# A change to a kernel

A Trainium2 kernel in raw Bass for eight cores. Each change is traced through the code before it is run; then its result is given, and at the end why.

## The inputs

From the reference program:

~~~python
D_MODEL = 1024
BATCH = 1
SEQ = 1024
DEPTH = 1
N_HEADS_A = 16
N_KV_A = 2
HEAD_DIM_A = 64
GROUP_A = N_HEADS_A // N_KV_A
CMP_BLOCK = 32
CMP_STRIDE = 16
CMP_HIDDEN = 128
SEL_BLOCK = 64
SEL_TOPK = 16
WINDOW = 512
Q_BLOCK = 128
N_HEADS_R = 4
KEY_DIM_R = 128
VAL_DIM_R = 256
RET_CHUNK = 128
D_FF = ((8 * D_MODEL + 767) // 768) * 256
ROPE_THETA = 10000.0
EPS = 1e-6
NEG = -1e30
BIG = 1e9
W_Q_A = N_HEADS_A * HEAD_DIM_A
W_KV_A = 3 * 2 * N_KV_A * HEAD_DIM_A
W_G_A = 3 * N_HEADS_A
W_Q_R = N_HEADS_R * KEY_DIM_R
W_K_R = N_HEADS_R * KEY_DIM_R
W_V_R = N_HEADS_R * VAL_DIM_R
W_G_R = N_HEADS_R * VAL_DIM_R
W_MERGE = 2 * D_MODEL
IN_WIDTHS = (W_Q_A, W_KV_A, W_G_A, W_Q_R, W_K_R, W_V_R, W_G_R, W_MERGE)
IN_SPLITS = tuple(int(v) for v in np.cumsum(IN_WIDTHS)[:-1])
N_IN = sum(IN_WIDTHS)
kernel_name = "nsa_retention_gated_hybrid_block"
_drawn_inputs = setup_inputs
def setup_inputs(seed: int = 0) -> dict:
    key = jax.random.key(seed)
    ks = jax.random.split(key, 20)
    f32 = jnp.float32
    L = DEPTH
    nrm = lambda k, shape, s: jax.random.normal(k, shape, f32) * s
    gain = lambda k: 1.0 + 0.1 * jax.random.normal(k, (L, D_MODEL), f32)
    cmp_in = CMP_BLOCK * HEAD_DIM_A
    return {
        "x": jax.random.normal(ks[0], (BATCH, SEQ, D_MODEL), f32),
        "g_pre_mix": gain(ks[1]),
        "w_in": nrm(ks[2], (L, D_MODEL, N_IN), D_MODEL ** -0.5),
        "cmp_pos_k": nrm(ks[3], (L, CMP_BLOCK, HEAD_DIM_A), 0.1),
        "cmp_w1_k": nrm(ks[4], (L, cmp_in, CMP_HIDDEN), cmp_in ** -0.5),
        "cmp_w2_k": nrm(ks[5], (L, CMP_HIDDEN, HEAD_DIM_A), CMP_HIDDEN ** -0.5),
        "cmp_pos_v": nrm(ks[6], (L, CMP_BLOCK, HEAD_DIM_A), 0.1),
        "cmp_w1_v": nrm(ks[7], (L, cmp_in, CMP_HIDDEN), cmp_in ** -0.5),
        "cmp_w2_v": nrm(ks[8], (L, CMP_HIDDEN, HEAD_DIM_A), CMP_HIDDEN ** -0.5),
        "w_branch_a": nrm(ks[9], (L, N_HEADS_A * HEAD_DIM_A, D_MODEL), (N_HEADS_A * HEAD_DIM_A) ** -0.5),
        "w_branch_b": nrm(ks[10], (L, N_HEADS_R * VAL_DIM_R, D_MODEL), (N_HEADS_R * VAL_DIM_R) ** -0.5),
        "w_out": nrm(ks[11], (L, D_MODEL, D_MODEL), D_MODEL ** -0.5),
        "g_post_mix": gain(ks[12]),
        "g_pre_ffn": gain(ks[13]),
        "w_ffn_gate": nrm(ks[14], (L, D_MODEL, D_FF), D_MODEL ** -0.5),
        "w_ffn_up": nrm(ks[15], (L, D_MODEL, D_FF), D_MODEL ** -0.5),
        "w_ffn_down": nrm(ks[16], (L, D_FF, D_MODEL), D_FF ** -0.5),
        "g_post_ffn": gain(ks[17]),
    }
def setup_inputs(seed=0):
    import zlib
    import numpy as np
    out = dict(_drawn_inputs(seed))
    spreads = {}
    factors = {'cmp_pos_k': 8.0}
    for name, (base, spread) in spreads.items():
        noise = np.random.default_rng([zlib.crc32(name.encode()), seed]).standard_normal(out[name].shape)
        drawn = base * np.exp(spread * noise) if base else spread * noise
        out[name] = __import__('jax').numpy.asarray(drawn.astype(out[name].dtype))
    for name, factor in factors.items():
        out[name] = (out[name] * factor).astype(out[name].dtype)
    return out
~~~

## The kernel

This version passes the check below. Parts that the changes do not touch are left out, as marked.

~~~python
from contextlib import ExitStack
import concourse.bass as bass
from concourse import mybir
F32 = mybir.dt.float32
FR = mybir.dt.float32r
ALU = mybir.AluOpType
ACT = mybir.ActivationFunctionType
AX = mybir.AxisListType
P = 128
CORES = 8
S = 1024
D = 1024
KC = D // P
CH = S // P
OWN = CH - 1
WIN0 = OWN - 4
NWIN = CH - WIN0
HALF = 512
DH = 64
KV = 2
HEADS = 16
# ... lines 22 to 27 left out
ATT_SCALE = DH ** -0.5
# ... lines 29 to 31 left out
FILLERS = ("gate",) * 2 + ("merge",) * 4 + ("b",) * 2
# ... lines 33 to 56 left out
N_MASK = 2 * P + DH
C_W2K, C_W2V = C_MASK + N_MASK, C_MASK + N_MASK + P
C_POS = C_W2V + DH
# ... lines 60 to 62 left out
def layer(nc, xt_d, x_d, w_d, const_d, rope_d, pad_d, gain_d, out_d):
    with ExitStack() as ctx:
        def sem(name):
            return ctx.enter_context(nc.semaphore(name))
        def tile(scope, name, shape, dt=F32):
            return scope.enter_context(nc.sbuf_tensor(name, [P, *shape], dt))
        def weight_slots(scope, name, n):
# ... lines 70 to 72 left out
            return [(raw[:, i, :], lo[:, i, :], hi[:, i, :]) for lo in [tile(scope, f"w_lo_{name}", [n, BLOCK], FR)]
                    for hi in [tile(scope, f"w_hi_{name}", [n, BLOCK], FR)] for i in range(n)]
        slots = weight_slots(ctx, "ring", 4)
        const = tile(ctx, "const_table", [N_CONST])
# ... lines 77 to 82 stand in the diff
        ident = const[:, C_ID:C_ID + P]
        scb = ExitStack()
        G = tile(scb, "ret_state_pre", [KC, RH * P])
# ... lines 86 to 88 left out
        wsel, ysum = tile(sck, "sel_weight_T", [2, P]), tile(sck, "att_y_parts", [2 * P])
# ... lines 90 to 95 left out
        wrows = tile(scv, "win_kv_rows", [2, NWIN, P])
# ... lines 97 to 101 left out
        xr = tile(sc1, "x_rows", [2, D])
        xsh = tile(sc1, "x_rows_hi", [D], FR)
        xsl = tile(sc1, "x_rows_lo", [D], FR)
# ... lines 105 to 121 left out
        klw = tile(sc2, "win_k_lo_pad", [KV, NWIN * P], FR)
        kch = tile(sc2, "cmp_k_hi", [KV, DH], FR)
        kcl = tile(sc2, "cmp_k_lo", [KV, DH], FR)
        maskr = tile(sc2, "masks_r", [N_MASK], FR)
        identr = tile(sc2, "ident_r", [P], FR)
        gates = tile(sc2, "gates", [3 * HEADS])
# ... lines 128 to 130 left out
        qrow = tile(sc2b, "q_rows", [D])
        qt = tile(sc2b, "q_rope_part", [HALF])
# ... lines 133 to 143 left out
        sc3 = ExitStack()
        q2 = tile(sc3, "q_hi_lo", [HEADS, P], FR)
        q1 = tile(sc3, "q_hi_one", [4, P], FR)
        Pw = tile(sc3, "probs_win_cmp", [3, NWIN * P + DH])
# ... lines 148 to 156 stand in the diff
        sco = ExitStack()
        vS = tile(sco, "sel_v_hi_lo", [CH, KV, P], FR)
        vW = tile(sco, "win_v_hi_lo", [NWIN, KV, P], FR)
# ... lines 160 to 163 left out
        glog = tile(scg, "ret_gate", [D])
# ... lines 165 to 168 left out
        gain = tile(sc4, "gain_rows", [3, D])
        tile(sc4, "left_free", [768])
        tile(sc4, "gates_and_branches_in_place", [4 * D])
        slots += weight_slots(sc4, "last", 2)
        sc4a = ExitStack()
        tb = tile(sc4a, "branch_b_gated", [D])
        mix = tile(sc4a, "mix", [D])
# ... lines 176 to 180 left out
        xown = tile(sc4, "x_own", [D])
        xg = tile(sc4, "x_own_gained", [D])
# ... lines 183 to 198 left out
        def split_of(b):
            _, lo, hi = slots[SLOT[b]]
# ... lines 201 to 216 left out
        def split_act(act, b):
# ... lines 218 to 220 left out
            nc.scalar.activation(split_of(b)[0], raw_of(b), ACT.Copy).then_inc(block_hi, 1)
        def half_split_act(act, b, half):
# ... lines 223 to 225 left out
            done = nc.scalar.activation(split_of(b)[0][:, at], raw_of(b)[:, at], ACT.Copy)
            if half == 1:
                done.then_inc(block_hi, 1)
# ... lines 229 to 231 left out
        def wait_hi(engine, b):
            if b in DVE_HI:
                engine.wait_ge(block_hi_dve, DVE_HI.index(b) + 1)
            else:
                engine.wait_ge(block_hi, sum(e not in DVE_HI for e in range(b + 1)))
        def split_pool(pool, b):
            wait_hi(pool, b)
            hi, lo = split_of(b)
            nc.gpsimd.tensor_tensor(lo, raw_of(b), hi.bitcast(F32), ALU.subtract).then_inc(block_lo_pool, 1)
        def half_split_pool(pool, b, half):
# ... lines 242 to 244 left out
            hi, lo = split_of(b)
            done = nc.gpsimd.tensor_tensor(lo[:, at], raw_of(b)[:, at], hi[:, at].bitcast(F32), ALU.subtract)
            if half == 1:
                done.then_inc(block_lo_pool, 1)
# ... lines 249 to 253 left out
        def split_dve(dve, b):
            wait_hi(dve, b)
            hi, lo = split_of(b)
            nc.vector.tensor_tensor(lo, raw_of(b), hi.bitcast(F32), ALU.subtract).then_inc(block_lo, 1)
# ... lines 258 to 261 left out
        def project_pe(pe, out, xh, xl, b, n, per, k0=0, k1=KC, wait=True, count=True):
            for k in range(k0, k1):
# ... lines 264 to 268 left out
                hi, lo = split_of(blk)
                at = slice(r * n, (r + 1) * n)
                mm = matmul3(out, xh[:, k, :], xl[:, k, :], hi[:, at], lo[:, at], k == 0, k == KC - 1)
                if count and r == per - 1:
                    mm.then_inc(multiplied, 1)
            return mm
        xt_loaded, xr_loaded = [sem(f"x_T_loaded{i}") for i in range(2)], [sem(f"x_rows_loaded{i}") for i in range(2)]
# ... lines 276 to 281 stand in the diff
        kp_hi, kp_lo, xs_hi, xs_lo = sem("ret_k_hi"), sem("ret_k_lo"), sem("x_rows_hi"), sem("x_rows_lo")
        g_done, g_added = sem("ret_pre_done"), sem("ret_pre_added")
        def x_of(c):
            return (xh0, xl0) if c % 2 == 0 else (xh1, xl1)
        XH, XL = x_of(OWN)
        def key_rows(c):
            return kodd[:] if c % 2 == OWN % 2 else kev[:]
        def state_pe(pe, c):
            pe.wait_ge(kp_lo, c + 1)
            pe.wait_ge(xs_lo, c + 1)
            for f in range(KC):
# ... lines 293 to 295 left out
                at = slice(f * P, (f + 1) * P)
                matmul3(ps[:, 5 + i % 3, :], xsh[:, at], xsl[:, at], kph[:, c % 2, :], kpl[:, c % 2, :],
                        True, True).then_inc(g_done, 1)
        def stage1_pe(pe):
            for c in range(CH):
# ... lines 301 to 304 left out
                if c == 0:
                    project_pe(pe, ps[:, 0, :], xh, xl, B_KV, HALF, 4, 0, 4, count=False)
                    pe.wait_ge(x_lo, x_n(0))
                project_pe(pe, ps[:, c % 2, :], xh, xl, B_KV, HALF, 4, 0 if c else 4, wait=c == 0, count=False).then_inc(kv_done, 1)
                if c >= 2:
                    pe.wait_ge(kr_out, RH * (c - 1))
                project_pe(pe, ps[:, 3 + c % 2, :], xh, xl, B_KR, HALF, 4, wait=c == 0, count=False).then_inc(kr_done, 1)
# ... lines 312 to 322 left out
        def x_hi_act(act, c, first=False):
# ... lines 324 to 329 left out
            nc.scalar.activation(x_of(c)[0][:, k], xt[:, c % 2, k], ACT.Copy).then_inc(x_hi, 1)
# ... lines 331 to 347 left out
        def stage1_act(act):
# ... lines 349 to 361 left out
            for c in range(CH):
# ... lines 363 to 367 left out
                for dst, at in ((vs, 2 * P), (vcr, 3 * P), (rows, 0)):
                    w = 2 * P if dst is rows else P
                    done = nc.scalar.activation(dst[:, c, :], ps[:, c % 2, at:at + w], ACT.Copy, scale=rstd[:, c:c + 1])
                done.then_inc(kv_out, 1)
# ... lines 372 to 379 left out
                for h in range(RH):
                    at = slice(h * P, (h + 1) * P)
                    nc.scalar.activation(key_rows(c)[:, at], ps[:, 3 + c % 2, at], ACT.Copy,
                                         scale=kscale[:, c, h:h + 1]).then_inc(kr_out, 1)
                if c >= WIN0:
                    act.wait_ge(kw_done, c - WIN0 + 1)
                    nc.scalar.activation(wrows[:, :, c - WIN0, :], ps[:, 2, 0:2 * P].rearrange("p (a n) -> p a n", a=2), ACT.Copy,
                                         scale=rstd[:, c:c + 1]).then_inc(kw_out, 1)
# ... lines 388 to 395 left out
        def x_lo_dve(dve, c, first=False):
# ... lines 397 to 399 left out
            nc.vector.tensor_tensor(xl[:, k], xt[:, c % 2, k], xh[:, k].bitcast(F32), ALU.subtract).then_inc(x_lo, 1)
        def x_mean_dve(dve, c):
            col = slice(c, c + 1)
            dve.wait_ge(x_sq, c + 1)
            nc.vector.tensor_scalar(ms[:, col], ss[:, col], 1.0 / D, EPS, ALU.mult, ALU.add).then_inc(x_ms, 1)
        def x_scale_dve(dve, c):
            col = slice(c, c + 1)
            dve.wait_ge(x_rms, c + 1)
            nc.vector.reciprocal(rstd[:, col], rms[:, col]).then_inc(x_rstd, 1)
            dve.wait_ge(x_rstd, c + 1)
            decay = const[:, C_DK + RH * c:C_DK + RH * (c + 1)]
            if c < OWN:
                nc.vector.tensor_scalar(kscale[:, c, :], decay, rstd[:, col], rstd[:, col], ALU.mult, ALU.mult)\
# ... lines 413 to 418 stand in the diff
                dve.wait_ge(g_done, i + 1)
                g = const[:, C_GT + f:C_GT + f + 1]
                if c == 0:
                    nc.vector.tensor_scalar(G[:, f, :], ps[:, 5 + i % 3, :], g, None, ALU.mult).then_inc(g_added, 1)
                else:
                    dve.wait_ge(g_added, i - KC + 1)
                    nc.vector.scalar_tensor_tensor(out=G[:, f, :], in0=ps[:, 5 + i % 3, :], scalar=g, in1=G[:, f, :],
                                                   op0=ALU.mult, op1=ALU.add).then_inc(g_added, 1)
        def keys_lo_dve(dve, c):
            dve.wait_ge(kp_hi, c + 1)
            nc.vector.tensor_tensor(kpl[:, c % 2, :], key_rows(c), kph[:, c % 2, :].bitcast(F32), ALU.subtract).then_inc(kp_lo, 1)
        def rows_lo_dve(dve, c):
            dve.wait_ge(xs_hi, c + 1)
            nc.vector.tensor_tensor(xsl[:], xr[:, c % 2, :], xsh[:].bitcast(F32), ALU.subtract).then_inc(xs_lo, 1)
        def stage1_dve(dve):
            def first_block(at, hi_done, lo_done):
                dve.wait_ge(hi_done, 1)
                hi, lo = split_of(0)
                nc.vector.tensor_tensor(lo[:, at], raw_of(0)[:, at], hi[:, at].bitcast(F32), ALU.subtract).then_inc(lo_done, 1)
            dve.wait_ge(gains_loaded, 16)
            x_lo_dve(dve, 0, first=True)
            first_block(slice(0, BLOCK // 2), first_hi, first_lo)
            x_lo_dve(dve, 0)
            first_block(slice(BLOCK // 2, BLOCK), block_hi, block_lo)
# ... lines 443 to 465 left out
        def rope_pool(pool, x, part, table, heads, half, done):
# ... lines 467 to 471 left out
            tt(p4[:, :, 0, :], x4[:, :, 1, :], of(2), ALU.mult).then_inc(rope_step, 1)
# ... lines 473 to 534 left out
        qa_out, gate_out, qr_out = sem("q_out"), sem("gate_out"), sem("ret_q_out")
# ... lines 536 to 547 left out
        rs_own = rstd[:, OWN:OWN + 1]
# ... lines 549 to 576 left out
        def mlp_pe(pe, t):
# ... lines 578 to 583 left out
            src = (kcs, vcs)[t]
# ... lines 585 to 606 left out
        Q_BANKS, CMP_BANK = (2, 0), 1
# ... lines 608 to 669 left out
        def turned_keys_act(act, i):
            hi, _, at, w = turned_keys(i)
            act.wait_ge(t_done, i + 1)
            for v in range(KV):
                half = slice(64 * v, 64 * v + 64)
                done = nc.scalar.activation(hi[half, v, at], ps[half, t_bank(i), 0:w], ACT.Copy)
            done.then_inc(t_act, 1)
        def turned_keys_dve(dve, i):
            hi, lo, at, w = turned_keys(i)
            dve.wait_ge(t_act, i + 1)
            for v in range(KV):
                half = slice(64 * v, 64 * v + 64)
                done = nc.vector.tensor_tensor(lo[0:64, v, at], ps[half, t_bank(i), 0:w], hi[half, v, at].bitcast(F32),
                                               ALU.subtract)
            done.then_inc(t_dve, 1)
# ... lines 685 to 687 left out
        def turned_cmp_act(act, i):
            dst, at = turned_cmp(i)
            act.wait_ge(t_done, i + 1)
            nc.scalar.activation(dst[0:64, 0, at], ps[0:64, t_bank(i), :], ACT.Copy).then_inc(t_act, 1)
# ... lines 692 to 695 left out
        def state_split_act(act, h):
# ... lines 697 to 700 left out
            nc.scalar.activation(GH[:], G[:, :, h * P:(h + 1) * P], ACT.Copy).then_inc(gs_hi, 1)
        def state_split_dve(dve, h):
            dve.wait_ge(gs_hi, h + 1)
            nc.vector.tensor_tensor(GL[:], G[:, :, h * P:(h + 1) * P], GH[:].bitcast(F32), ALU.subtract).then_inc(gs_lo, 1)
        def value_out_act(act, h):
# ... lines 706 to 708 left out
            nc.scalar.activation(vo[:, h % 2, :], ps[:, vr_bank(h), 0:DV], ACT.Copy, scale=rs_own).then_inc(vo_out, 1)
# ... lines 710 to 712 left out
        def hidden_act(act, t):
            act.wait_ge(cmp_mlp, t + 1)
            nc.scalar.activation(hb[:, t:t + 1], hidden_of(t)[:, 0, NCMP + 1:NCMP + 2], ACT.Copy).then_inc(cmp_hb, 1)
            act.wait_ge(cmp_hb, t + 1)
            nc.scalar.activation(hid[:, t, :].rearrange("p (v n) -> p v n", v=KV), hidden_of(t)[:, :, 0:NCMP], ACT.Gelu_apprx_tanh, bias=hb[:, t:t + 1])\
                .then_inc(cmp_hid, 1)
        def o_out_act(act, h):
            act.wait_ge(o_done, h + 1)
            nc.scalar.activation(ret[:, h, :], ps[:, O_BANKS[h], 0:DV], ACT.Copy).then_inc(o_out, 1)
        def stage2_act(act):
            for b in range(B_QA + 1, B_GATE + 1):
                split_act(act, b)
            turned_keys_act(act, T_KS0)
# ... lines 726 to 735 stand in the diff
            turned_cmp_act(act, T_VC1)
            split_act(act, B_VR)
            act.wait_ge(multiplied, n_mult(B_GATE))
            nc.scalar.activation(gates[:], ps[:, 2, 0:48], ACT.Copy, scale=rs_own).then_inc(gate_out, 1)
# ... lines 740 to 742 left out
            for h in range(RH):
                at = slice(h * P, (h + 1) * P)
                nc.scalar.activation(qrr[:, at], ps[:, 3, at], ACT.Copy, scale=qscale[:, h:h + 1]).then_inc(qr_out, 1)
# ... lines 746 to 749 left out
            nc.scalar.activation(kT[:, 0:256], ps[:, t_bank(T_K), 0:256], ACT.Copy).then_inc(t_act, 1)
# ... lines 751 to 757 left out
            nc.scalar.activation(qdT[:, 0:256], ps[:, t_bank(T_Q), 0:256], ACT.Copy).then_inc(t_act, 1)
# ... lines 759 to 764 left out
            nc.scalar.activation(gates[:], gates[:], ACT.Exp, scale=-1.0).then_inc(g_exp, 1)
# ... lines 766 to 769 left out
            nc.scalar.activation(kch[:, :, 0:NCMP], ps[:, CMP_BANK, 0:KV * NCMP].rearrange("p (v n) -> p v n", v=KV), ACT.Copy)\
                .then_inc(cmp_out, 1)
            nc.scalar.activation(vC[0:NCMP, :, 0:DH], ps[0:NCMP, CMP_BANK, 256:256 + P].rearrange("p (v n) -> p v n", v=KV),
                                 ACT.Copy).then_inc(cmp_out, 1)
# ... lines 774 to 784 left out
        def turned_q_act(act, g):
            act.wait_ge(tq_done, g + 1)
# ... lines 787 to 796 stand in the diff
                src = ps[64 * a:64 * a + 64, Q_BANKS[g], :].rearrange("p (h n) -> p h n", h=4)
                done = nc.vector.tensor_tensor(q2[64:128, 8 * g + a:8 * g + 8:2, :], src,
                                               q2[0:64, 8 * g + a:8 * g + 8:2, :].bitcast(F32), ALU.subtract)
            done.then_inc(q_lo, 1)
# ... lines 801 to 803 left out
        def stage2_dve(dve):
# ... lines 805 to 814 left out
            nc.vector.tensor_scalar(qscale[:], const[:, C_DQ:C_DQ + RH], rs_own, None, ALU.mult).then_inc(q_scale, 1)
# ... lines 816 to 818 left out
            for t, x in enumerate((kcs, vcs)):
                for v in range(KV):
                    done = nc.vector.tensor_copy(x[:, v, S:S + 32:2], const[:, C_POS + 16 * t:C_POS + 16 * (t + 1)])
                done.then_inc(cmp_pos, 1)
# ... lines 823 to 839 left out
            nc.vector.tensor_tensor(im[:], ps[:, INNER_BANK, :], const[:, C_DEC:C_DEC + RH * P], ALU.mult).then_inc(im_out, 1)
# ... lines 841 to 849 left out
            dve.wait_ge(cmp_mlp, 2)
            nc.vector.memset(q1[64:128].bitcast(F32), 0.0).then_inc(q_zero, 1)
# ... lines 852 to 858 stand in the diff
            nc.vector.reciprocal(gates[:], gates[:]).then_inc(g_inv, 1)
            dve.wait_ge(g_inv, 1)
            nc.vector.tensor_scalar(gates[:, 0:48:3], gates[:, 0:48:3], const[:, C_VALID:C_VALID + 1], None, ALU.mult)\
# ... lines 862 to 865 left out
            nc.vector.tensor_tensor(kcl[0:64, :, 0:NCMP], ps[0:64, CMP_BANK, 0:KV * NCMP].rearrange("p (v n) -> p v n", v=KV),
                                    kch[0:64, :, 0:NCMP].bitcast(F32), ALU.subtract).then_inc(cmp_lo, 1)
            nc.vector.tensor_tensor(vC[0:NCMP, :, DH:P], ps[0:NCMP, CMP_BANK, 256:256 + P].rearrange("p (v n) -> p v n", v=KV),
                                    vC[0:NCMP, :, 0:DH].bitcast(F32), ALU.subtract).then_inc(cmp_lo, 1)
# ... lines 870 to 879 left out
        def norm_stats_dve(dve):
# ... lines 881 to 884 left out
            nc.vector.tensor_scalar(lnv[:, 0, :], mv[:, :, 1], EPS, None, ALU.add).then_inc(ln_ve, 1)
        def norm_dve(dve, h):
            if h == 0:
                dve.wait_ge(ln_std, 1)
                nc.vector.reciprocal(lnv[:, 2, :], lnv[:, 1, :]).then_inc(ln_rs, 1)
                dve.wait_ge(ln_rs, 1)
            nc.vector.tensor_scalar(ret[:, h, :], ret[:, h, :], mv[:, h, 0:1], lnv[:, 2, h:h + 1],
                                    ALU.subtract, ALU.mult).then_inc(ret_ln, 1)
        def norm_pool(pool):
# ... lines 894 to 896 left out
            nc.gpsimd.tensor_tensor(flat, flat, glog[:], ALU.mult).then_inc(r_y, 1)
        def stage2_pool(pool):
            split_pool(pool, B_QA + 2)
            pool.wait_ge(qa_out, 1)
            rope_pool(pool, qrow[:, 0:HALF], qt[:], const[:, C_ROPEA:C_ROPEA + 96], 8, 32, q_roped)
            for t, (i, x) in enumerate(((T_KC1, kcs), (T_VC1, vcs))):
# ... lines 903 to 912 left out
            pool.wait_ge(qa_out, 2)
            rope_pool(pool, qrow[:, HALF:D], qt[:], const[:, C_ROPEA:C_ROPEA + 96], 8, 32, q_roped)
# ... lines 915 to 919 left out
            for v in range(KV):
                there, here = slice(64 * (1 - v), 64 * (1 - v) + 64), slice(64 * v, 64 * v + 64)
                for x in (kk, kkw):
                    pool.dma_start(x[there, v, :], x[here, v, :]).then_inc(keys_twice, 16)
            for n, (x, v) in enumerate(((vs[:], vS), (wrows[:, 1], vW))):
                x = x.rearrange("p c (v d) -> p c v d", v=KV)
                nc.gpsimd.tensor_copy(v[:, :, :, 0:DH], x).then_inc(v_hi, 1)
# ... lines 927 to 937 stand in the diff
        q_zero, q_one = sem("q_zeros_set"), sem("q_ones_set")
        BR = {"cmp": 0, "sel": 1, "win": 2}
        GROUPS = [[("sel", kb) for kb in range(4)], [("sel", kb) for kb in range(4, 8)],
                  [("win", kb) for kb in range(4)], [("win", 4), ("cmp", 5)]]
        STEPS = 4 * HEADS
        O_BANK, F_BANK, T_BANK = 6, 7, 4
        def step(s):
            return 2 * (s // 8) + s % 2, s % 8 // 2
        def turned_by(p, part):
            return 8 * (p // 2) + 4 * part + 3 + p % 2
# ... lines 948 to 963 left out
        def scores_pe(pe, p, part):
# ... lines 965 to 972 left out
            if part == 0:
                pe.wait_ge(q_set, p + 1)
            if p >= 1:
                pe.wait_ge(att_exp, 3 * p - 2 if part == 0 else 3 * p)
            if part == 0:
                keys(ps[:, 0, :], kk[:, kv, 0:HALF], klo[:, kv, 0:HALF], [])
                keys(ps[:, 1, :], kk[:, kv, HALF:S], klo[:, kv, HALF:S], [(3 * P, P, diag)]).then_inc(att_s, 1)
            else:
# ... lines 981 to 984 left out
                nc.tensor.matmul(ps[:, 3, P:P + DH], q1[0:64, p % 4, :], kcl[0:64, kv, :], start=False, stop=True)\
                    .then_inc(att_s, 1)
        def probs_pe(pe, s):
            p, g = step(s)
            pe.wait_ge(*((att_exp, 3 * p + 1) if g < 2 else (att_p, p + 1)))
# ... lines 990 to 998 left out
        def pv_pe(pe, u):
            pair, g = divmod(u, 4)
# ... lines 1001 to 1014 left out
        def fill_pe(pe, m0, m1):
            for m in range(m0, m1):
# ... lines 1017 to 1023 left out
                hi, lo = turned[0] if FILLERS[j] == "b" else (XH, XL)
# ... lines 1025 to 1048 left out
        def probs_act(act, s):
# ... lines 1050 to 1054 left out
            if g == 3:
                if s >= 8:
                    act.wait_ge(y_sum, 2 * (s // 8) - 1)
                nc.scalar.activation(wsel[:, s % 2, :], ps[:, T_BANK + s % 2, 2 * P:3 * P], ACT.Copy).then_inc(w_sel, 1)
            nc.scalar.activation(pth[u % 2][:, s % 2, 0:w], ps[:, T_BANK + s % 2, 0:w], ACT.Copy).then_inc(pt_hi, 1)
        def probs_dve(dve, s):
# ... lines 1061 to 1063 left out
            nc.vector.tensor_tensor(ptl[u % 2][:, s % 2, 0:w], ps[:, T_BANK + s % 2, 0:w],
                                    pth[u % 2][:, s % 2, 0:w].bitcast(F32), ALU.subtract).then_inc(pt_lo, 1)
        def two_banks(b):
            return ps[:, b:b + 2, :].rearrange("p a n -> p (a n)")
# ... lines 1068 to 1080 stand in the diff
                exp("win", Pw[:, p % 3, 0:NWIN * P], two_banks(2)[:, 0:NWIN * P])
                exp("cmp", Pw[:, p % 3, NWIN * P:NWIN * P + DH], ps[:, 3, P:P + DH])
        def fill_act(act, j):
            act.wait_ge(multiplied, n_mult(B_FILL + 2 * j + 1))
            if FILLERS[j] == "b":
                dst, scale = ret[:].rearrange("p h e -> p (h e)"), 1.0
            else:
# ... lines 1088 to 1122 stand in the diff
                    if s - 1 == FILLED_AT[j]:
                        fill_act(act, j)
# ... lines 1125 to 1133 stand in the diff
                    nc.scalar.activation(lnv[:, 1, :], lnv[:, 0, :], ACT.Sqrt).then_inc(ln_std, 1)
                    act.wait_ge(fill_out, 2)
                    nc.scalar.activation(glog[:], glog[:], ACT.Silu).then_inc(r_silu, 1)
# ... lines 1137 to 1145 left out
            act.wait_ge(fill_out, N_FILL)
            nc.scalar.activation(mlog[:], mlog[:], ACT.Sigmoid).then_inc(m_sig, 1)
        def max_dve(dve, p, part):
# ... lines 1149 to 1176 stand in the diff
                done = nc.gpsimd.tensor_tensor(x, x, w, ALU.mult)
            done.then_inc(att_p, 1)
        def stage3_pool(pool):
            split_pool(pool, B_FILL + 1)
            for p in range(2):
# ... lines 1182 to 1189 stand in the diff
                    if s in (SPLIT_AT[b], SPLIT_AT[b] + 1):
                        half_split_pool(pool, b, s - SPLIT_AT[b])
        def stage3_dve(dve):
            for s in range(STEPS):
                if s % 2 == 1 and s >= 3 and s - 2 + 8 <= STEPS:
                    weights_dve(dve, *next_part(s - 3))
                probs_dve(dve, s)
                if s % 2 == 0 and s + 8 < STEPS:
                    max_dve(dve, *next_part(s))
# ... lines 1199 to 1212 stand in the diff
                if s in range(2, 2 + RH):
                    stats_dve(dve, s - 2)
                if s == 2 + RH:
                    norm_stats_dve(dve)
# ... lines 1217 to 1224 stand in the diff
        o_gain, o_nrm, x_mid, h_row = sem("o_gained"), sem("o_normed"), sem("x_mid_done"), sem("h_rows")
        sqrt_ready, x_gained = sem("sqrt_ready"), sem("x_own_gained")
        h_sq, h_ms, h_rms, h_rs = sem("h_sq"), sem("h_ms"), sem("h_rms"), sem("h_rstd")
# ... lines 1228 to 1231 left out
        def rows_pe(pe, i, src):
            if i >= 1:
                pe.wait_ge(tr_lo, i)
            for j in range(4):
                mm = nc.tensor.transpose(ps[:, ROW_BANKS[i], j * P:(j + 1) * P],
                                         src[:, (4 * (i % 2) + j) * P:(4 * (i % 2) + j + 1) * P], ident)
# ... lines 1238 to 1242 left out
        TURNED = {"mix": (0, 2), "h": (1, 4)}
        def turned_of(i):
            hi, lo = turned[1 if i >= 4 else 0]
            at = (slice(None), slice(4 * (i % 2), 4 * (i % 2) + 4), slice(None))
            return hi[at], lo[at], ps[:, ROW_BANKS[i], :].rearrange("p (k n) -> p k n", k=4)
        def rows_act(act, i):
            hi, _, bank = turned_of(i)
            act.wait_ge(tr, i + 1)
            nc.scalar.activation(hi, bank, ACT.Copy).then_inc(tr_hi, 1)
        def rows_dve(dve, i):
            hi, lo, bank = turned_of(i)
            dve.wait_ge(tr_hi, i + 1)
            nc.vector.tensor_tensor(lo, bank, hi.bitcast(F32), ALU.subtract).then_inc(tr_lo, 1)
        def rows_project_pe(pe, which, b, bank, half, k0=0, k1=4):
            if which == "att":
                pe.wait_ge(att_y, HEADS // 4 * (half + 1))
                hi, lo = turned[1]
            else:
                pe.wait_ge(tr_lo, TURNED[which][1] + half + 1)
                hi, lo = turned[TURNED[which][0]]
# ... lines 1263 to 1267 left out
        def ffn_down_pe(pe, j):
# ... lines 1269 to 1273 left out
            hi, lo = split_of(b)
# ... lines 1275 to 1289 left out
        def stage4_pe(pe):
            def turn_rows(i, done, src):
                pe.wait_ge(done, i % 2 + 1)
                rows_pe(pe, i, src)
            pe.wait_ge(att_exp, 3 * HEADS)
# ... lines 1295 to 1312 left out
            for j in range(2, FCH):
                if j >= 3:
                    pe.wait_ge(f_hid, j - 2)
                for half in range(2):
                    rows_project_pe(pe, "h", GATE_UP[j][half], gate_up_bank(j), half)
# ... lines 1318 to 1324 left out
        def sq_act(act, src, col, junk, done):
            nc.scalar.activation(junk, src, ACT.Square, accum_out=tot[:, col:col + 1]).then_inc(done, 1)
# ... lines 1327 to 1331 left out
            return range(until(j - 1) if j else B_FFN + 6, until(j))
        def stage4_act(act):
# ... lines 1334 to 1340 stand in the diff
            rows_act(act, 2)
            splits(range(B_WO + 2, B_FFN))
            rows_act(act, 3)
            splits(range(B_FFN, B_FFN + 2))
            for g in range(2):
                act.wait_ge(multiplied, n_mult(B_WO + 2 + g))
                sq_act(act, ps[:, 6 + g, :], g, junk4[:, g * HALF:(g + 1) * HALF], o_sq)
# ... lines 1348 to 1359 left out
            for j in range(FCH):
# ... lines 1361 to 1366 left out
                nc.scalar.activation(sg[:, j % 2, :], ps[:, gate_up_bank(j), 0:256], ACT.Silu, scale=tot[:, 9:10]).then_inc(f_silu, 1)
# ... lines 1368 to 1378 left out
        def hidden_hi_act(act, j):
# ... lines 1380 to 1382 left out
            nc.scalar.activation(hth[:, j % 2, :], ps[:, hidden_bank(j), 0:256], ACT.Copy).then_inc(f_hi, 1)
        def hidden_lo_dve(dve, j):
            dve.wait_ge(f_hi, j + 1)
            nc.vector.tensor_tensor(htl[:, j % 2, :], ps[:, hidden_bank(j), 0:256], hth[:, j % 2, :].bitcast(F32),
                                    ALU.subtract).then_inc(f_lo, 1)
        def rows_mean_dve(dve, c, sq, add, m):
            dve.wait_ge(sq, 2)
            nc.vector.tensor_tensor(tot[:, c + 2:c + 3], tot[:, c:c + 1], tot[:, c + 1:c + 2], ALU.add).then_inc(add, 1)
            dve.wait_ge(add, 1)
            nc.vector.tensor_scalar(tot[:, c + 3:c + 4], tot[:, c + 2:c + 3], 1.0 / D, EPS, ALU.mult, ALU.add).then_inc(m, 1)
# ... lines 1393 to 1396 left out
        def stage4_dve(dve):
# ... lines 1398 to 1401 left out
            def half(g):
# ... lines 1403 to 1512 left out
def kernel(**inputs):
# ... lines 1514 to 1545 left out
        at = slice(256 * j, 256 * (j + 1))
# ... lines 1547 to 1555 left out
    def rope(pos, d):
        half = d // 2
# ... lines 1558 to 1579 left out
    for core in range(CORES):
# ... lines 1581 to 1608 left out
~~~

## The check

Each version is built for the chip and then run in the instruction-level simulator with its race detector on. The run must end, and the outputs must be finite and agree with the reference within bounds. A version can fail by a data race, a semaphore race, a deadlock, NaN or inf, wrong values, a read of memory that it has not written, or a refusal by the build. The simulator fills memory that was never written with NaN and refuses most reads of bytes that still belong to an earlier tile.

## Change 1, to the kernel above

~~~diff
--- before.py
+++ after.py
@@ -77,6 +77,7 @@
         ss, ms, rms, rstd = (tile(ctx, n, [CH]) for n in ("sum_sq", "mean_sq", "rms", "rstd"))
         kscale = tile(ctx, "key_scale", [CH, RH])
         qscale = tile(ctx, "query_scale", [RH])
+        aqscale = tile(ctx, "att_query_scale", [1])
         tot = tile(ctx, "row_stats", [16])
         bst, mv, lnv = tile(ctx, "ret_bn", [RH, 6]), tile(ctx, "ret_mean_var", [RH, 2]), tile(ctx, "ret_ln", [3, RH])
         ps = ctx.enter_context(nc.psum_tensor("ps", [P, 8, HALF], F32))
@@ -148,9 +149,9 @@
         Ps = tile(sc3, "probs_sel", [3, S])
         pth.append(tile(sc3, "probs_T_hi_odd", [2, HALF], FR))
         ptl = [tile(sc3, f"probs_T_lo_{i}", [2, HALF], FR) for i in ("even", "odd")]
-        mx, nm, ls, lm, li = (tile(sc3, n, [2, 3]) for n in ("row_max", "neg_max", "row_sum", "row_sum_held", "row_sum_inv"))
+        nm, ls, li = (tile(sc3, n, [2, 3]) for n in ("neg_max", "row_sum", "row_sum_inv"))
         rg = tile(sc3, "row_weight", [4, 3])
-        ylo, yT = tile(sc3, "att_y_lo_part", [2 * P]), tile(sc3, "att_y_T", [P])
+        ya, yb, yT = (tile(sc3, n, [P]) for n in ("att_y_near", "att_y_far", "att_y_T"))
         sc3.close()
         sc2.close()
         scv.close()
@@ -276,6 +277,7 @@
         x_first_loaded = sem("x_T_first_half_loaded")
         x_gain, x_hi, x_lo = sem("x_gained"), sem("x_hi"), sem("x_lo")
         x_sq, x_ms, x_rms, x_rstd, x_ks = sem("x_sq"), sem("x_ms"), sem("x_rms"), sem("x_rstd"), sem("x_key_scale")
+        aq_scale = sem("att_query_scale")
         kv_out, kr_out, kw_out = sem("kv_out"), sem("kr_out"), sem("kw_out")
         kv_roped, kr_roped, kw_roped = sem("kv_roped"), sem("kr_roped"), sem("kw_roped")
         rope_step = sem("rope_step")
@@ -413,6 +415,7 @@
                     .then_inc(x_ks, 1)
             else:
                 nc.vector.tensor_scalar(kscale[:, c, :], decay, rstd[:, col], None, ALU.mult).then_inc(x_ks, 1)
+                nc.vector.tensor_scalar(aqscale[:], rstd[:, col], ATT_SCALE, None, ALU.mult).then_inc(aq_scale, 1)
         def state_dve(dve, c):
             for f in range(KC):
                 i = KC * c + f
@@ -726,10 +729,11 @@
             turned_cmp_act(act, T_KC0)
             turned_cmp_act(act, T_VC0)
             act.wait_ge(multiplied, n_mult(B_QA + 1))
-            nc.scalar.activation(qrow[:, 0:HALF], ps[:, 0, :], ACT.Copy, scale=rs_own).then_inc(qa_out, 1)
+            act.wait_ge(aq_scale, 1)
+            nc.scalar.activation(qrow[:, 0:HALF], ps[:, 0, :], ACT.Copy, scale=aqscale[:]).then_inc(qa_out, 1)
             split_act(act, B_QR)
             act.wait_ge(multiplied, n_mult(B_QA + 3))
-            nc.scalar.activation(qrow[:, HALF:D], ps[:, 1, :], ACT.Copy, scale=rs_own).then_inc(qa_out, 1)
+            nc.scalar.activation(qrow[:, HALF:D], ps[:, 1, :], ACT.Copy, scale=aqscale[:]).then_inc(qa_out, 1)
             split_act(act, B_QR + 1)
             turned_keys_act(act, T_KS1)
             turned_cmp_act(act, T_KC1)
@@ -787,10 +791,10 @@
             for a in range(2):
                 src = ps[64 * a:64 * a + 64, Q_BANKS[g], :].rearrange("p (h n) -> p h n", h=4)
                 nc.scalar.activation(q2[0:64, 8 * g + a:8 * g + 8:2, :], src, ACT.Copy).then_inc(q_hi, 1)
-        def query_dve(dve, p):
+        def query(engine, ops, p):
             if p >= 4:
-                dve.wait_ge(att_s, 2 * (p - 4) + 2)
-            nc.vector.tensor_copy(q1[0:64, p % 4, :], q2[0:64, p, :].bitcast(F32)).then_inc(q_set, 1)
+                engine.wait_ge(att_s, 2 * (p - 4) + 2)
+            ops.tensor_copy(q1[0:64, p % 4, :], q2[0:64, p, :].bitcast(F32)).then_inc(q_set, 1)
         def turned_q_dve(dve, g):
             dve.wait_ge(q_hi, 2 * g + 2)
             for a in range(2):
@@ -852,7 +856,7 @@
             dve.wait_ge(q_zero, 1)
             nc.vector.memset(q1[64:65].bitcast(F32), 1.0).then_inc(q_one, 1)
             for p in range(4):
-                query_dve(dve, p)
+                query(dve, nc.vector, p)
             dve.wait_ge(g_exp, 1)
             nc.vector.tensor_scalar(gates[:], gates[:], 1.0, None, ALU.add).then_inc(g_one, 1)
             dve.wait_ge(g_one, 1)
@@ -927,11 +931,11 @@
                 pool.wait_ge(v_hi, n + 1)
                 nc.gpsimd.tensor_tensor(v[:, :, :, DH:P], x, v[:, :, :, 0:DH].bitcast(F32), ALU.subtract).then_inc(v_lo, 1)
         tq_done, q_hi, q_lo, q_set = sem("q_turned"), sem("q_hi"), sem("q_lo"), sem("q_rows_set")
-        att_s, att_mx, att_nm, att_exp = sem("att_scores"), sem("att_max"), sem("att_neg_max"), sem("att_exp")
+        att_s, att_nm, att_exp = sem("att_scores"), sem("att_neg_max"), sem("att_exp")
         att_c, att_w, att_p = sem("att_weight_steps"), sem("att_weights"), sem("att_probs_weighted")
         att_t, pt_hi, pt_lo = sem("att_turned"), sem("probs_T_hi"), sem("probs_T_lo")
         w_sel, y_sum = sem("sel_weight_T"), sem("att_y_parts")
-        y_lo, y_T, y_hi, att_y = sem("att_y_lo_part"), sem("att_y_T"), sem("att_y_T_hi"), sem("att_y_T_lo")
+        y_T, y_hi, att_y = sem("att_y_T"), sem("att_y_T_hi"), sem("att_y_T_lo")
         v_hi, v_lo = sem("v_hi"), sem("v_lo")
         g_exp, g_one, g_inv, g_ok = sem("gate_exp"), sem("gate_one"), sem("gate_sigmoid"), sem("gate_valid")
         fill_out, r_silu, r_y = sem("fill_out"), sem("ret_silu"), sem("ret_y_done")
@@ -1068,13 +1072,13 @@
         def exp_act(act, p, part):
             def exp(kind, out, src):
                 b = BR[kind]
-                nc.scalar.activation(out, src, ACT.Exp, bias=nm[:, p % 2, b:b + 1], scale=ATT_SCALE,
+                nc.scalar.activation(out, src, ACT.Exp, bias=nm[:, p % 2, b:b + 1],
                                      accum_out=ls[:, p % 2, b:b + 1]).then_inc(att_exp, 1)
             act.wait_ge(att_nm, 2 * p + part + 1)
             if p >= 3:
                 act.wait_ge(att_t, turned_by(p - 3, part))
             if p >= 2:
-                act.wait_ge(att_w, 2 * p - 3 + part)
+                act.wait_ge(att_w, 3 * (p - 2) + (1 if part == 0 else 3))
             if part == 0:
                 exp("sel", Ps[:, p % 3, :], two_banks(0))
             else:
@@ -1088,35 +1092,33 @@
                 dst, scale = (glog if FILLERS[j] == "gate" else mlog)[:], rs_own
             at = j - FILLERS.index(FILLERS[j])
             nc.scalar.activation(dst[:, at * HALF:(at + 1) * HALF], ps[:, F_BANK, :], ACT.Copy, scale=scale).then_inc(fill_out, 1)
-        def pair_act(act, pair):
-            act.wait_ge(y_sum, 2 * pair + 2)
-            if pair >= 1:
-                act.wait_ge(y_T, pair)
-            nc.scalar.activation(ylo[0:64, :], ysum[64:128, :], ACT.Copy).then_inc(y_lo, 1)
         def pair_hi_act(act, pair):
             act.wait_ge(y_T, pair + 1)
             nc.scalar.activation(turned[1][0][:, pair, :], yT[:], ACT.Copy).then_inc(y_hi, 1)
         def pair_sum_dve(dve, pair):
             dve.wait_ge(pv_done, 4 * pair + 4)
             dve.wait_ge(w_sel, 2 * pair + 2)
-            if pair >= 1:
-                dve.wait_ge(y_T, pair)
             nc.vector.tensor_tensor(ysum[:], ps[:, O_BANK, 2 * P:4 * P], wsel[:].rearrange("p a n -> p (a n)"), ALU.mult)\
                 .then_inc(y_sum, 1)
             dve.wait_ge(y_sum, 2 * pair + 1)
-            nc.vector.tensor_tensor(ysum[:], ps[:, O_BANK, 0:2 * P], ysum[:], ALU.add).then_inc(y_sum, 1)
-        def pair_dve(dve, pair):
-            dve.wait_ge(y_lo, pair + 1)
             if pair >= 1:
-                dve.wait_ge(y_hi, pair)
+                dve.wait_ge(y_T, pair)
             for a in range(2):
-                at = slice(a * P, (a + 1) * P)
-                done = nc.vector.tensor_tensor(yT[64 * a:64 * a + 64, :], ysum[0:64, at], ylo[0:64, at], ALU.add)
-            done.then_inc(y_T, 1)
-        def pair_lo_dve(dve, pair):
-            dve.wait_ge(y_hi, pair + 1)
+                here, at = slice(64 * a, 64 * a + 64), slice(a * P, (a + 1) * P)
+                for part, out in ((a, ya), (1 - a, yb)):
+                    half = slice(64 * part, 64 * part + 64)
+                    done = nc.vector.tensor_tensor(out[here, :], ps[half, O_BANK, at], ysum[half, at], ALU.add)
+            done.then_inc(y_sum, 1)
+        def pair_add(engine, ops, pair):
+            engine.wait_ge(y_sum, 2 * pair + 2)
+            if pair >= 1:
+                engine.wait_ge(y_hi, pair)
+                engine.wait_ge(att_y, pair)
+            ops.tensor_tensor(yT[:], ya[:], yb[:], ALU.add).then_inc(y_T, 1)
+        def pair_lo(engine, ops, pair):
+            engine.wait_ge(y_hi, pair + 1)
             hi, lo = turned[1]
-            nc.vector.tensor_tensor(lo[:, pair, :], yT[:], hi[:, pair, :].bitcast(F32), ALU.subtract).then_inc(att_y, 1)
+            ops.tensor_tensor(lo[:, pair, :], yT[:], hi[:, pair, :].bitcast(F32), ALU.subtract).then_inc(att_y, 1)
         def stage3_act(act):
             for s in range(STEPS):
                 for j in range(N_FILL):
@@ -1125,9 +1127,7 @@
                 probs_act(act, s)
                 if s % 2 == 1 and s + 8 <= STEPS:
                     exp_act(act, *next_part(s - 1))
-                if s % 8 == 2 and s >= 8:
-                    pair_act(act, s // 8 - 1)
-                if s % 8 == 3 and s >= 8:
+                if s % 8 == 5 and s >= 8:
                     pair_hi_act(act, s // 8 - 1)
                 if s == NORM_AT:
                     act.wait_ge(ln_ve, 1)
@@ -1149,28 +1149,24 @@
             i = p % 2
             dve.wait_ge(att_s, 2 * p + part + 1)
             if part == 0:
-                nc.vector.reduce_max(mx[:, i, 1:2], two_banks(0), AX.X).then_inc(att_mx, 1)
-                dve.wait_ge(att_mx, 3 * p + 1)
-                nc.vector.tensor_scalar(nm[:, i, 1:2], mx[:, i, 1:2], -ATT_SCALE, None, ALU.mult).then_inc(att_nm, 1)
+                nc.vector.reduce_max(nm[:, i, 1:2], two_banks(0), AX.X, negate=True).then_inc(att_nm, 1)
             else:
-                nc.vector.reduce_max(mx[:, i, 2:3], two_banks(2)[:, 0:NWIN * P], AX.X).then_inc(att_mx, 1)
-                nc.vector.reduce_max(mx[:, i, 0:1], ps[:, 3, P:P + DH], AX.X).then_inc(att_mx, 1)
-                dve.wait_ge(att_mx, 3 * p + 3)
-                nc.vector.tensor_scalar(nm[:, i, 0:3:2], mx[:, i, 0:3:2], -ATT_SCALE, None, ALU.mult).then_inc(att_nm, 1)
+                nc.vector.reduce_max(nm[:, i, 2:3], two_banks(2)[:, 0:NWIN * P], AX.X, negate=True)
+                nc.vector.reduce_max(nm[:, i, 0:1], ps[:, 3, P:P + DH], AX.X, negate=True).then_inc(att_nm, 1)
         def weights_dve(dve, p, part):
-            i, b = p % 2, slice(1, 2) if part == 0 else slice(0, 3, 2)
-            n = 2 * (2 * p + part)
-            g = gates[:, 3 * p + 1:3 * p + 2] if part == 0 else gates[:, 3 * p:3 * p + 3:2]
-            dve.wait_ge(att_exp, 3 * p + (1 if part == 0 else 3))
-            nc.vector.tensor_scalar(lm[:, i, b], ls[:, i, b], 1e-30, None, ALU.max).then_inc(att_c, 1)
-            dve.wait_ge(att_c, n + 1)
-            nc.vector.reciprocal(li[:, i, b], lm[:, i, b]).then_inc(att_c, 1)
-            dve.wait_ge(att_c, n + 2)
+            i = p % 2
+            branches = (1,) if part == 0 else (2, 0)
+            for n, b in enumerate(branches):
+                dve.wait_ge(att_exp, 3 * p + 1 + part + n)
+                nc.vector.reciprocal(li[:, i, b:b + 1], ls[:, i, b:b + 1]).then_inc(att_c, 1)
             if p >= 4:
                 dve.wait_ge(att_t, turned_by(p - 4, 1))
-            nc.vector.tensor_tensor(rg[:, p % 4, b], li[:, i, b], g, ALU.mult).then_inc(att_w, 1)
+            for n, b in enumerate(branches):
+                dve.wait_ge(att_c, 3 * p + 1 + part + n)
+                nc.vector.tensor_scalar(rg[:, p % 4, b:b + 1], li[:, i, b:b + 1], 1e30, gates[:, 3 * p + b:3 * p + b + 1],
+                                        ALU.min, ALU.mult).then_inc(att_w, 1)
         def weigh_pool(pool, p):
-            pool.wait_ge(att_w, 2 * p + 2)
+            pool.wait_ge(att_w, 3 * p + 3)
             for kind, at in (("win", slice(0, NWIN * P)), ("cmp", slice(NWIN * P, NWIN * P + DH))):
                 x = Pw[:, p % 3, at]
                 w = rg[:, p % 4, BR[kind]:BR[kind] + 1].to_broadcast([P, at.stop - at.start])
@@ -1182,8 +1178,14 @@
                 split_pool(pool, B_FILL + 2 + p)
                 weigh_pool(pool, p)
             for s in range(STEPS):
+                if s % 4 == 1 and s // 4 + 4 < HEADS:
+                    query(pool, nc.gpsimd, s // 4 + 4)
+                if s % 8 == 3 and s >= 8:
+                    pair_add(pool, nc.gpsimd, s // 8 - 1)
                 if s % 4 == 3 and s + 6 < STEPS:
                     weigh_pool(pool, next_part(s - 1)[0])
+                if s % 8 == 6 and s >= 8:
+                    pair_lo(pool, nc.gpsimd, s // 8 - 1)
                 if s == NORM_AT + RH:
                     norm_pool(pool)
                 for b in SPLIT_AT:
@@ -1199,14 +1201,8 @@
                 for b in DVE_HI:
                     if s == SPLIT_AT[b] - 1:
                         hi_dve(dve, b)
-                if s % 4 == 1 and s // 4 + 4 < HEADS:
-                    query_dve(dve, s // 4 + 4)
                 if s % 8 == 1 and s >= 8:
                     pair_sum_dve(dve, s // 8 - 1)
-                if s % 8 == 2 and s >= 8:
-                    pair_dve(dve, s // 8 - 1)
-                if s % 8 == 3 and s >= 8:
-                    pair_lo_dve(dve, s // 8 - 1)
                 for i in range(2):
                     if s - 1 == TURN_AT[i]:
                         rows_dve(dve, i)
@@ -1217,8 +1213,8 @@
                 if s in range(NORM_AT + 1, NORM_AT + 1 + RH):
                     norm_dve(dve, s - NORM_AT - 1)
             pair_sum_dve(dve, HEADS // 2 - 1)
-            pair_dve(dve, HEADS // 2 - 1)
-            pair_lo_dve(dve, HEADS // 2 - 1)
+            pair_add(dve, nc.vector, HEADS // 2 - 1)
+            pair_lo(dve, nc.vector, HEADS // 2 - 1)
         tr, tr_hi, tr_lo = sem("rows_turned"), sem("rows_T_hi"), sem("rows_T_lo")
         m_sig, b_out, a_out, mixed = sem("merge_sigmoid"), sem("branch_b_out"), sem("branch_a_out"), sem("mixed")
         o_sq, o_sum, o_ms, o_rms, o_rs = sem("o_sq"), sem("o_sum"), sem("o_ms"), sem("o_rms"), sem("o_rstd")
@@ -1334,7 +1330,6 @@
             def splits(blocks):
                 for b in blocks:
                     split_act(act, b)
-            pair_act(act, HEADS // 2 - 1)
             pair_hi_act(act, HEADS // 2 - 1)
             splits(range(ATT_SPLITS.stop, B_WO + 2))
             sqrt_ready_act(act)
~~~

### Trace

1. The hunks, in order.
- `aqscale` [P,1] is added in `ctx`, written on DVE at chunk OWN, with new semaphore `aq_scale`.
- In `sc3`, `mx` and `lm` go, and `ylo` [256] + `yT` [128] become `ya`, `yb`, `yT` [128] each.
- The two `qrow` evacuations use `aqscale` in place of `rs_own`, and `exp` loses `scale=ATT_SCALE`.
- `query` takes an engine: p 0..3 on DVE, p 4..15 on Pool.
- `att_mx` and `y_lo` go. `reduce_max` writes `nm` directly with `negate=True`.
- `weights_dve` runs one branch at a time; `att_c` and `att_w` now step by 3 per head.
- `pair_act` goes. `pair_sum_dve` does four half adds; `pair_add` and `pair_lo` run on Pool for pairs 0..6 and on DVE for pair 7. `pair_hi_act` moves from s%8==3 to 5.

2. `aqscale`. `nc.vector.tensor_scalar(aqscale[:], rstd[:, col], ATT_SCALE, None, ALU.mult)` sits after `dve.wait_ge(x_rstd, c + 1)`, so `rstd` has landed. It runs only in the `else` of `c < OWN`, so once, and `aq_scale` reaches 1. ACT waits for 1 before its first read; the second read is later on that queue. The scale operand is a [P,1] fp32 pointer, as `rs_own` was.

3. Does moving the 1/8 alter the mathematics? RoPE and the turns of q are linear, so raw scores become scaled scores, and 1/8 is a power of two. The mask terms are added unscaled through the ones row and the `diag` matmul, so they are now eight times stronger after the exponent; masked entries still vanish. A fully masked row gives equal scores, exponent 0 and terms of 1. The bias must be minus the maximum of scaled scores, and that is what a negated maximum without factor holds. Values agree.

4. `nm` without `mx`. Could `max_dve` overwrite `nm[:, p%2]` while `exp` of p-2 reads it? It waits `att_s >= 2p+part+1`; the scores of p part 0 waited `att_exp >= 3p-2`, and for p=2 that is 4, past both exps of head 0. Part 1 waits 3p. Ordered. Part 1 issues two reduces with one increment on the second; the Trainium skill's PSUM page calls the VectorE queue strict FIFO, and the second's completion follows the first's. The dropped `att_mx` wait guarded a read that no longer exists. The `negate` operand is the one new keyword; the skill does not say how it behaves, and its plain meaning, a negated result, fits.

5. `weights_dve` counts. Part 0 of p: wait `att_exp` 3p+1, reciprocal of b=1, `att_c` becomes 3p+1, then wait 3p+1. Part 1: branches (2, 0); waits 3p+2 (win) and 3p+3 (cmp), the order in which `exp_act` issues win then cmp; `att_c` becomes 3p+2 and 3p+3, and both waits match. For p=0: 1, 2, 3. For p=7: 22, 23, 24. For p=15: 46, 47, 48. The gate column 3p+b matches the old slices. The operands are an immediate 1e30 and an fp32 pointer; the skill's scalar operand page has an immediate as fp32 whatever the other scalar's dtype.

6. Users of `att_w`. `exp_act` at p waits 3(p-2)+1 or +3 before `ls[:, p%2]` is rewritten: p=2 part 0 waits 1, part 1 waits 3. `att_w` follows a reciprocal already awaited through `att_c`, so `ls` has been read. `weigh_pool` waits 3p+3. Lines 990 to 998 of `probs_pe` are unseen, but its visible gate for g>=2 is `att_p`, which follows `att_w`. The clamp's move from sum to inverse is harmless: each sum holds a term of exp(0).

7. `query` on Pool. Pool runs p=4 at s=1, p=5 at s=5, p=15 at s=45. `q1[p%4]` reuse: `att_s >= 2(p-4)+2` is raised by PE's part 1 matmul of head p-4, the last visible reader. Is the `q2` read ordered after ACT's write? `weigh_pool(0)` and `(1)` come first on Pool and wait `att_w` 3 and 6, from DVE instructions behind the four DVE queries, because weights read `gates`, computed after them. Heads 8 and up are read from s=17, well behind `weigh_pool(2)`, fed from inside `stage3_dve`, so all of `stage2_dve` lies before it. The data edge is carried.

8. Could `q_set` be met by the wrong engine's increment? The wait for 2, 3 or 4 must mean DVE's copies. Pool's first increment needs `att_w >= 6`, raised on DVE behind its four increments of `q_set`. So 1..4 are DVE's and 5..16 Pool's, in order.

9. `pair_sum_dve`. The multiply writes `ysum`, `y_sum` becomes 2·pair+1, and DVE waits for it. Then four adds: a=0 writes `ya[0:64]` from partitions 0:64 and `yb[0:64]` from 64:128; a=1 writes `ya[64:128]` from 64:128 and `yb[64:128]` from 0:64. The sum `ya+yb` is the old near plus far part for each head. Both inputs start in one quadrant, with one in PSUM and one in SBUF; an output half displaced from its inputs has the form of `turned_keys_dve`. One increment on the last add gives 2·pair+2, after all reads of O_BANK as before.

10. Removed waits. The early `y_T` wait protected `ysum` from ACT's `pair_act`, which is gone; `ysum` is now read only by DVE's own adds, ahead on the same FIFO, with awaited DVE increments in between. `ya` and `yb` are protected by `y_T >= pair` before the adds: pair 1 waits for Pool's add of pair 0. `yT` is rewritten after `y_hi >= pair` (ACT's read) and `att_y >= pair` (the read by `pair_lo`). `pair_lo` waits `y_hi >= pair+1`, which also covers Pool's own write of `yT`.

11. Is there a wait cycle? Pair 0: DVE sums at s=9, Pool adds at 11, ACT copies at 13, Pool subtracts at 14. Before 11, Pool's `weigh_pool` at s=7 handles p=3, needing `att_w` 12 from DVE step 9, where weights precede `pair_sum_dve`. At 11, `pair_add` precedes `weigh_pool(4)`, fed by DVE at 13. ACT step 13 needs turned probabilities of head 3, whose `att_p` came from Pool s=7, and `att_w` 10 for head 5, already raised. The old Pool loop already reached two steps ahead at each weigh. Nothing points backward.

12. The last pair. Pool ends with add 6 at s=59 and subtract 6 at s=62. DVE's `pair_add(7)` waits `y_sum` 16, `y_hi` 7, `att_y` 7, so `y_T` 8 and `att_y` 8 cannot overtake Pool's 7. ACT's `pair_hi_act(7)` opens stage 4's work and waits `y_T` 8. No two-engine mix on a value.

13. Hardware rules and space. Pool touches only SBUF, and its FR outputs resemble `split_pool`. The `sc3` sizes: 384 floats before and after for the y tiles, 48 bytes less for the small ones, 4 more for `aqscale`. The later aliasing of `sc4` onto this area is left out in part; the printed shift is small.

14. Weighing: the riskiest access is Pool's rewrite of `yT` and `q1` under semaphores shared with DVE; `engine.wait_ge(att_y, pair)` and the `att_w` wait in `weigh_pool` close it. What stays uncertain is `negate` and hidden aliases. The forecast is a pass.

Verdict before the run: it passes the check (chance of passing: 85 in 100).

### Result

The version passed the check. It also gave the right result on a Trainium2 chip.

## Why change 1 passed

A near version failed with a data race:

~~~text
PsumBankConflict: PSUM bank conflict (core 0): Activation READ(ps) and the earlier DVE READ(ps) both use PSUM bank 3, partitions 0-31, and nothing orders them: the earlier instruction is DVE instruction #174 and engine Activation is only synchronized with DVE instructions through #173.
Prior Instruction I-5003 : DVE TensorReduce out=[dt.float32@neg_max_set:[[6, 128], [1, 1]]] in=[dt.float32@ps_set+1664:[[4096, 128], [1, 64]]] op=AluOpType.max axis=AxisListType.X negate=True  update:S[att_neg_max]++1
[cut]
~~~

From that version to this one:

~~~diff
--- before.py
+++ after.py
@@ -1073,7 +1073,7 @@
             def exp(kind, out, src):
                 b = BR[kind]
-                act.wait_ge(att_nm, 3 * p + {"sel": 1, "win": 2, "cmp": 3}[kind])
                 nc.scalar.activation(out, src, ACT.Exp, bias=nm[:, p % 2, b:b + 1],
                                      accum_out=ls[:, p % 2, b:b + 1]).then_inc(att_exp, 1)
+            act.wait_ge(att_nm, 2 * p + part + 1)
             if p >= 3:
                 act.wait_ge(att_t, turned_by(p - 3, part))
@@ -1152,5 +1152,5 @@
                 nc.vector.reduce_max(nm[:, i, 1:2], two_banks(0), AX.X, negate=True).then_inc(att_nm, 1)
             else:
-                nc.vector.reduce_max(nm[:, i, 2:3], two_banks(2)[:, 0:NWIN * P], AX.X, negate=True).then_inc(att_nm, 1)
+                nc.vector.reduce_max(nm[:, i, 2:3], two_banks(2)[:, 0:NWIN * P], AX.X, negate=True)
                 nc.vector.reduce_max(nm[:, i, 0:1], ps[:, 3, P:P + DH], AX.X, negate=True).then_inc(att_nm, 1)
         def weights_dve(dve, p, part):
~~~

The easiest place to break is bank 3, which holds two score sets. `NWIN` is 5, so `two_banks(2)[:, 0:NWIN * P]` covers bank 2 and columns 0 to 127 of bank 3. The cmp scores lie in `ps[:, 3, P:P + DH]`, columns 128 to 191. ACT must therefore not start the win exp while DVE's cmp reduction runs, although the columns are disjoint. The PSUM page of the Trainium skill gives the rule: two engines on one bank and quadrant collide, reads against reads included.

In this version part 1 increments `att_nm` only on the second reduction, and `act.wait_ge(att_nm, 2 * p + part + 1)` stands before both exps. Count 2p+2 means the cmp reduction is complete; VectorE's strict FIFO puts the win reduction ahead of it.

The near version incremented on each reduction and let the win exp go at 3p+2. The message names a DVE TensorReduce at `ps_set+1664`, which is 3·512+128, 64 wide: the cmp reduction, #174, with ACT synchronized only through #173. The ACT instruction is not named, but the counts leave only the win exp: #173 is the win reduction just ahead of #174, the sel exp reads banks 0 and 1, and the cmp exp waits for 3p+3, which is #174's own count. No chip run of the near version is shown, but the page reports measured collisions for this pairing.

Elsewhere, Pool's rewrite of `yT` is closed by waits on `y_hi` and `att_y`.

The trace in hindsight. The forecast was right. Step 4 decided it only in part: it established that both `nm` writes precede the wait, but never examined ACT and DVE reading bank 3 together, the risk that the near version shows. One detail in it is false: "past both exps of head 0"; a head has three exps, sel, win and cmp, and count 4 covers these three and head 1's sel. Steps 5 and 12 recount correctly: `att_c` ends at 48, and `y_T` and `att_y` at 8. Steps 7 and 11 rest on the unprinted `next_part`, and step 13 on partly unprinted aliasing. Step 4's doubt about `negate` and step 14's about aliases are settled by the simulator pass for the check, and the chip run also gave the right result.

To carry over. When a change moves or drops the increment between two DVE reductions whose PSUM operands share a bank, check that the consumer on ACT waits for the last reader of that bank, even where the columns are disjoint and both sides only read.
